# A change to a kernel

A Trainium2 kernel in raw Bass. Each change is traced through the code before it is run; then its result is given, and at the end why.

## The inputs

From the reference program:

~~~python
D_MODEL = 1024
BATCH = 1
SEQ = 512
DEPTH = 2
CHUNK = 64
D_MIX = 2 * D_MODEL
D_BRANCH = D_MIX // 4
EPS = 1e-6
SWA_HEADS = 8
SWA_KV_HEADS = 2
SWA_HEAD_DIM = D_BRANCH // SWA_HEADS
WINDOW = 128
WINDOW_CHUNKS = WINDOW // CHUNK
ROPE_THETA = 500000.0
ROPE_DIM = SWA_HEAD_DIM // 4
GLA_HEADS = 4
GLA_KEY_DIM = D_BRANCH // 2 // GLA_HEADS
GLA_VAL_DIM = D_BRANCH // GLA_HEADS
GLA_GATE_RANK = 16
GLA_GATE_TAU = 16.0
SSD_HEADS = 8
SSD_HEAD_DIM = D_BRANCH // SSD_HEADS
SSD_GROUPS = 2
SSD_STATE = 128
SSD_CONV = 4
SSD_CONV_CH = D_BRANCH + 2 * SSD_GROUPS * SSD_STATE
MLSTM_HEADS = 4
MLSTM_HEAD_DIM = D_BRANCH // MLSTM_HEADS
MLSTM_CONV = 4
SWA_COLS = [D_BRANCH, SWA_KV_HEADS * SWA_HEAD_DIM, SWA_KV_HEADS * SWA_HEAD_DIM, D_BRANCH]
GLA_COLS = [GLA_HEADS * GLA_KEY_DIM, GLA_HEADS * GLA_KEY_DIM, D_BRANCH, D_BRANCH, GLA_GATE_RANK]
SSD_COLS = [SSD_CONV_CH, SSD_HEADS, D_BRANCH]
IN_SPLITS = SWA_COLS + GLA_COLS + SSD_COLS + MLSTM_COLS
N_IN = sum(IN_SPLITS)
~~~

The reference program's inputs, by name, type and shape:

~~~text
x: float32 [1, 512, 1024]
c: float32 [1, 1024]
positions: int32 [1, 512]
norm_g: float32 [2, 1024]
w_ada: float32 [2, 1024, 3072]
b_ada: float32 [2, 3072]
w_in: float32 [2, 1024, 6944]
swa_sinks: float32 [2, 8]
gla_w_gate: float32 [2, 16, 256]
gla_b_gate: float32 [2, 256]
gla_norm_g: float32 [2, 128]
ssd_conv_w: float32 [2, 4, 1024]
ssd_conv_b: float32 [2, 1024]
ssd_dt_bias: float32 [2, 8]
ssd_a_log: float32 [2, 8]
ssd_d: float32 [2, 8]
ssd_norm_g: float32 [2, 512]
mlstm_conv_w: float32 [2, 4, 1024]
mlstm_conv_b: float32 [2, 1024]
mlstm_i_bias: float32 [2, 4]
mlstm_f_bias: float32 [2, 4]
mlstm_norm_g: float32 [2, 512]
w_out: float32 [2, 2048, 1024]
final_g: float32 [1024]
~~~

## The kernel

This version passes the check below. Parts that the changes do not touch are left out, as marked.

~~~python
from contextlib import ExitStack
import numpy as np
import concourse.bass as bass
from concourse import mybir
F32 = mybir.dt.float32
F32R = mybir.dt.float32r
I32 = mybir.dt.int32
U8 = mybir.dt.uint8
ALU = mybir.AluOpType
ACT = mybir.ActivationFunctionType
AX_X = mybir.AxisListType.X
P = 128
D_MODEL = 1024
SEQ = 512
DEPTH = 2
EPS = 1e-6
KT_IN = D_MODEL // P
C = 128
NC = SEQ // C
D_BRANCH = 512
BT = D_BRANCH // P
NB = 8
WIN = 64
ROPE_THETA = 500000.0
ROPE_DIM = 16
LEVELS = [64, 32, 16, 8, 4, 2, 1]
IN_SPLITS = [512, 128, 128, 512, 256, 256, 512, 512, 16, 1024, 8, 512, 512, 512, 512, 4, 4, 512, 512]
IN_NAMES = ["aq", "ak", "av", "az", "gq", "gk", "gv", "gz", "lr", "xbc", "dt", "cz",
            "mq", "mk", "mv", "mi", "mf", "mo", "mz"]
IN_OFF = dict(zip(IN_NAMES, np.cumsum([0] + IN_SPLITS[:-1]).tolist()))
ORDER = ["m", "c", "g", "a"]
Y_TILE = {"m": 0, "c": 4, "g": 8, "a": 12}
Y_ROW = {"a": 0, "g": 512, "c": 1024, "m": 1536}
N_EARLY = 12
R_DT, R_I, R_LR, R_F = 0, 32, 64, 96
T_C, T_R, T_R2, T_ACS = 0, 32, 64, 96
COL = {}
_n = 0
for _name, _w in [("norm_g", 8), ("b_ada", 24), ("gla_b", 2), ("gla_g", 1), ("ssd_g", 4), ("m_g", 4),
                  ("conv_b", 16), ("conv_w", 64), ("ssd_d", 4), ("gate_b", 1), ("a_log", 1), ("sinks", 8)]:
    COL[_name] = _n
    _n += _w
N_COLS = _n
TILE_W = 1024
RING = 4
SPLIT_RING = 3
ADA_NEXT, ADA_ALL = 8, 12
def between(steps, fill):
    out, n = [], 0
    for i, s in enumerate(steps):
        out.append(s)
        want = (i + 1) * len(fill) // len(steps)
        out += fill[n:want]
        n = want
    return out
def make_schedule():
    def proj(name, n=4):
        return [("proj", name, t) for t in range(n)]
    s = [("modulate",), ("proj", "gate", 0), ("rows",), ("proj", "ak", 0),
         ("proj", "av", 0), ("rope", "ak", 0), ("proj", "mq", 0), ("av",)]
    s += proj("mq")[1:] + proj("mk") + [("ada", j) for j in range(ADA_NEXT, ADA_ALL)] + [("vtok", "mv")]
    s += [("ada_col", j) for j in range(ADA_NEXT, ADA_ALL)]
    mo, mz, xs, bc, cz = (proj(n) for n in ("mo", "mz", "xs", "bc", "cz"))
    s += [("tok",), mo[0], ("mk_tok",), ("m_qk", 0), mo[1], ("m_state", 0), ("m_decay", 0), xs[0], ("m_state", 1), mo[2],
          ("m_qk", 1), xs[1], ("m_state", 2), ("m_decay", 1), mo[3], ("m_num", 0), xs[2], ("m_qk", 2), mz[0],
          ("m_decay", 2), xs[3], ("m_num", 1), mz[1], ("m_qk", 3), bc[0], ("m_decay", 3), ("m_square", 0), mz[2],
          ("m_num", 2), ("m_square", 1), bc[1], ("m_norm", 0), mz[3], ("m_num", 3), ("m_square", 2), bc[2],
          ("m_norm", 1), cz[0], ("m_square", 3), bc[3], ("m_norm", 2), cz[1], ("m_norm", 3), cz[2], cz[3]]
    gq, gk, gz, aq, az = proj("gq", 2), proj("gk", 2), proj("gz"), proj("aq"), proj("az")
    s += [("c_cb", 0), ("c_cb", 1), ("c_x", 0), ("c_x", 1), ("c_x", 2), ("c_x", 3), gq[0], ("c_b", 0), ("c_b", 1),
          ("c_decay", 0), ("c_decay", 1), gq[1], ("c_state", 0), ("c_state", 1), ("c_state", 2),
          ("c_decay", 2), ("c_decay", 3), gk[0], ("c_y", 0), ("c_decay", 4), ("c_decay", 5), ("c_y", 1),
          ("c_decay", 6), ("c_decay", 7), gk[1], ("c_square", 0), ("c_y", 2), ("c_y", 3), ("c_norm", 0),
          ("c_square", 1), gz[0], ("c_norm", 1), ("g_gate",), ("g_scan",), ("vtok", "gv"), ("g_decay",), ("g_diag",),
          gz[1], ("g_ktok",), ("g_prep", 0), gz[2], ("g_state", 0), ("g_state", 1), ("g_state", 2)]
    fill = [[gz[3]], [aq[0]], [("rope", "aq", 0), aq[1]], [("rope", "aq", 1), aq[2]], [("rope", "aq", 2), aq[3]],
            [("rope", "aq", 3), az[0]], []]
    for i in range(len(LEVELS)):
        s += ([("g_prep", i + 1)] if i + 1 < len(LEVELS) else []) + [("g_level", i)] + fill[i] + [("g_merge", i)]
    s += [az[1], ("g_out", 0), ("g_out", 1), ("g_out", 2), ("g_out", 3), az[2], ("g_norm", 0), ("g_norm", 1),
          ("y_split", 0), az[3], ("g_norm", 2), ("g_norm", 3), ("y_split", 1)]
    o1 = [[("outa", j), ("out1", j)] for j in range(8)]
    s += [("outa", 0), ("outa", 1), ("a_s", 0), ("out1", 0), ("outa", 2), ("a_s", 1), ("out1", 1), ("a_pt", 0),
          ("out1", 2)]
    s += [("a_s", 2), ("a_pv", 0), ("a_pt", 1)] + o1[3] + [("a_s", 3), ("a_pv", 1)] + o1[4] + [("a_pt", 2)] + o1[5]
    s += [("a_pv", 2), ("a_pt", 3)] + o1[6] + [("a_pv", 3)] + o1[7]
    s += [("out2", j) for j in range(8)] + [("square",)]
    out, n = [], 0
    for step in s:
        out.append(step)
        if step[0] in ("outa", "out1") or step[0] == "out2" and step[1] % 2:
            n += 1
            out += [("ada", n - 8)] if 0 <= n - 8 < ADA_NEXT else []
            out += [("ada_col", n - 9)] if 0 <= n - 9 < ADA_NEXT else []
    s = out
    return s
SCHEDULE = make_schedule()
def tiles_of(step):
    kind = step[0]
    one = {"square": 1, "ada": 0, "ada_col": 1, "proj": 1, "av": 1, "rope": 1, "m_qk": 2, "m_decay": 2, "m_state": 2, "m_num": 2,
           "c_cb": 1, "c_x": 1, "c_b": 1, "c_state": 1, "c_decay": 1, "c_norm": 1, "g_ktok": 2, "g_gate": 2,
           "g_state": 1, "g_level": 2, "g_out": 1, "a_s": 2, "a_pt": 2, "a_pv": 1, "out1": 0, "out2": 1,
           "tok": 3, "mk_tok": 3, "vtok": 4, "m_norm": 1, "g_norm": 1, "g_diag": 4, "c_y": 3,
           "modulate": 0, "rows": 0, "y_split": 0, "g_prep": 0, "g_scan": 0, "m_square": 0, "c_square": 0, "g_decay": 0, "g_merge": 0}
    if kind == "outa":
        return [("out1", step[1], 0)]
    return [step + (i,) for i in range(one[kind])]
TILE = {}
# ... lines 109 to 111 left out
def weights_of(step):
    kind, arg = step[0], step[1:]
    if kind == "proj":
        return [arg]
    if kind == "vtok":
        return [(arg[0], q) for q in range(4)]
    if kind in ("outa", "out1"):
        return [("o1", arg[0], int(kind == "out1"))]
    if kind == "out2" and arg[0] % 2 == 0:
        return [("o2", arg[0] // 2)]
    return []
SPLITS = [w for s in SCHEDULE for w in weights_of(s)]
SPLIT_NO = {w: i for i, w in enumerate(SPLITS)}
WIDTH = {("o1", j, 1): 512 for j in range(8)}
USED_BY = {}
# ... lines 127 to 132 left out
        USED_BY[_w] = {"mv": ("vtok", _w[0], 3), "gv": ("vtok", _w[0], 3), "o1": ("out1", _w[1], 0),
                       "o2": ("out2", 2 * _w[1] + 1, 0)}.get(_w[0], ("proj",) + _w + (0,))
def releases(step):
    if step[0] == "out2":
        return [("o2", step[1] // 2)] if step[1] % 2 else []
    return weights_of(step)
def next_splits(step):
    n = [SPLIT_NO[w] + SPLIT_RING for w in releases(step)]
    n = [i if i < len(SPLITS) else None for i in n]
    return [i for i in n[:-1] if i is not None], [i for i in n[-1:] if i is not None]
GATE_SLAB_BEFORE = {5: 8, 7: 9, 9: 10, 11: 11}
LAST_PROJ = max(i for i, w in enumerate(SPLITS) if w[0] not in ("o1", "o2"))
NEXT_SLAB_BEFORE = {LAST_PROJ + (8 if j < 2 else 11) + j: j for j in range(ADA_NEXT)}
Y_SLOT = [10, 11, 12, 13, 14, 15, 4, 5, 6, 7, 8, 9, 0, 1, 2, 3]
def order_of(kinds):
    seen = [s[1:] for s in SCHEDULE if s[0] == "proj" and s[1] in kinds]
    return {k: i for i, k in enumerate(seen)}
CONV_NAMES = ("mq", "mk", "xs", "bc")
SILUS = order_of(CONV_NAMES + ("mz", "cz", "gz", "az"))
CONVS = order_of(CONV_NAMES)
CONV_TILE = {("xs", t): t for t in range(4)} | {("bc", t): 4 + t for t in range(4)} \
    | {("mq", t): 8 + t for t in range(4)} | {("mk", t): 12 + t for t in range(4)}
Z_OF = {"mz": "m", "cz": "c", "gz": "g", "az": "a"}
ROPES = {("ak", 0): 0} | {("aq", t): 1 + t for t in range(4)}
TWO_PI = 2.0 * np.pi
PI_HI = 6.28125
PI_MID = float(np.float32(np.floor((TWO_PI - PI_HI) * 2 ** 21) / 2 ** 21))
PI_LO = float(np.float32(TWO_PI - PI_HI - PI_MID))
ROUND = 12582912.0
PI_CLIP = 3.1415925
def bcast(ap, n):
    shape = list(ap.shape)
    return ap.unsqueeze(len(shape)).broadcast_to(shape + [n])
def mid_bcast(ap, n):
    p, a = ap.shape
    return ap.unsqueeze(1).broadcast_to([p, n, a])
def build(nc, xT_in, c_in, pos_in, cols_in, wgate_in, final_in, ada_first_in, ada_next_in, ada_gate_in, b_first_in, weights, consts_in, masks_in, x_kept, out):
    ctx = ExitStack()
    with ctx:
        def sb(name, shape, dt=F32):
            return ctx.enter_context(nc.sbuf_tensor(name, shape, dt))
# ... lines 174 to 176 left out
        assert nc.sbuf_base >= arena_at + 4 * arena_size
        def placed(name, at, shape, dt=F32):
            return nc.alloc_sbuf_tensor_at(name, shape, dt, offset=arena_at + 4 * at)
        xT = placed("xT", at_x, [P, KT_IN, SEQ])
        hT_hi = placed("hT_hi", at_x, [P, KT_IN, SEQ], F32R)
# ... lines 182 to 186 left out
        y_hi = placed("y_hi", at_r1 + 4096, [P, 16, SEQ], F32R)
        ring = sb("ring", [P, RING, TILE_W])
        w_hi = sb("w_hi", [P, SPLIT_RING, TILE_W], F32R)
        w_lo = sb("w_lo", [P, SPLIT_RING, TILE_W], F32R)
        ident = sb("ident", [P, P])
        ones = sb("ones", [P, P])
        causal = sb("causal", [P, P])
        rot = sb("rot", [P, P])
# ... lines 195 to 200 left out
        neg = sb("neg", [1, WIN])
        cols = sb("cols", [P, N_COLS])
        ccol = sb("ccol", [P, KT_IN])
        mod = sb("mod", [P, 24])
        factor = sb("factor", [P, KT_IN])
        small = sb("small", [P, 64])
        half_b = small[:, 0:16]
        half_mg = small[:, 16:20]
        neg_sinks = small[:, 20:28]
        a_col = small[0:8, 28:29]
        final_g = small[:, 32:40]
        scr_in = sb("scr_in", [P, 2, SEQ + 4])
        scr_acc = sb("scr_acc", [P, 2, SEQ])
# ... lines 214 to 226 left out
        r2 = sb("r2", [P, 4, SEQ])
        def cut(at, *shape):
            n = int(np.prod(shape))
            v = r1[:, at:at + n]
            if len(shape) == 2:
                v = v.rearrange("p (a b) -> p a b", a=shape[0])
            if len(shape) == 3:
                v = v.rearrange("p (a b c) -> p a b c", a=shape[0], b=shape[1])
            return v
        banks = [ctx.enter_context(nc.psum_tensor(f"bank{i}", [P, 512], F32)) for i in range(NB)]
        m_q, m_k, m_v = cut(0, 4, SEQ), cut(2048, 4, SEQ), cut(4096, NC, 512)
        m_kw, m_cs = cut(6144, 3, 512), cut(7680, 3, 512)
        m_w, m_pt, m_qw = cut(9216, 2, SEQ), cut(10240, 2, SEQ), cut(11264, 2, SEQ)
        m_em, m_ad, m_ns = cut(12288, 2, SEQ), cut(13312, SEQ), cut(13824, 3, 4)
        m_max = dtm[32:36, :]
        av_t = cut(12288, SEQ)
        ada_gate = cut(4096, ADA_ALL - ADA_NEXT, 2048)
        ada_next = placed("ada_next", at_h, [P, 2, 2048])
        ada_first = [placed("ada_first", at_y, [P, 4, 2048])[:, i, :] for i in range(4)] \
            + [cut(4096 + i * 2048, 2048) for i in range(4)]
        def ada_slab(j):
            return ada_next[:, j % 2, :] if j < ADA_NEXT else ada_gate[:, j - ADA_NEXT, :]
        def ada_count(j):
            return (j if j < ADA_NEXT else j - ADA_ALL) + ADA_ALL - ADA_NEXT + 1
        col_bank = banks[(TILE[("square", 0)][0] + 1) % NB]
        sum_bank = banks[TILE[("square", 0)][0]]
        m_o = yT[:, 12:16, :]
        g_q, g_k, g_v = cut(0, 2, SEQ), cut(1024, 2, SEQ), cut(2048, NC, 512)
        g_o = cut(0, 4, SEQ)
        c_x = yT[:, 8:12, :]
        c_b, c_c = r2[:, 0:2, :], r2[:, 2:4, :]
        c_xdt, c_xdd = cut(4096, NC, 512), cut(6144, 3, 512)
        c_bt, c_cb = cut(7680, 2, 384), cut(8448, 2, SEQ)
        c_sqs = cut(6144, 4, SEQ)
        c_ss, c_l = cut(9472, 3, 512), cut(11008, 4, SEQ)
        c_e2, c_tmp = cut(13056, SEQ), cut(13568, SEQ)
        g_att, g_b = cut(4096, 4, SEQ), cut(6144, 1024)
        g_g, g_d = cut(7168, 2, 1024), cut(9216, 1024)
        g_kt, g_s = cut(10240, 2, 384), cut(11008, 3, 512)
        g_qb, g_dec = cut(12544, 1024), cut(13568, 2, NC)
        g_sqs = cut(7168, 4, SEQ)
        a_q = r2
        a_p, a_pt, a_st = cut(0, 2, 1024), cut(2048, 2, 1024), cut(13600, 2, 40)
        masks_f = cut(2048, len(LEVELS), 64)
        layer = []
        def sem(name):
            s = ctx.enter_context(nc.semaphore(name))
            layer.append(s)
            return s
        bank_full = [sem(f"bank_full{i}") for i in range(NB)]
        bank_read = [sem(f"bank_read{i}") for i in range(NB)]
        w_in = [sem(f"w_in{i}") for i in range(RING)]
        ada_gate_w = [sem(f"ada_gate_w{i}") for i in range(ADA_ALL - ADA_NEXT)]
        ada_next_w = [sem(f"ada_next_w{i}") for i in range(2)]
        w_hi_ready, w_lo_ready, w_used = sem("w_hi_ready"), sem("w_lo_ready"), sem("w_used")
        x_back, ada_sum = sem("x_back"), sem("ada_sum")
        y_hi_ready, y_ready = sem("y_hi_ready"), sem("y_ready")
        layer_in = sem("layer_in")
# ... lines 285 to 287 left out
        sum_ready = sem("sum_ready")
        h_hi_ready, a_log_exp = sem("h_hi_ready"), sem("a_log_exp")
        conv_acc, conv_tanh, silu_out = sem("conv_acc"), sem("conv_tanh"), sem("silu_out")
        rope_cos, rope_out = sem("rope_cos"), sem("rope_out")
# ... lines 292 to 299 left out
        once = ctx.enter_context(nc.semaphore("once"))
        once_pos = ctx.enter_context(nc.semaphore("once_pos"))
        once_slab = ctx.enter_context(nc.semaphore("once_slab"))
        once_x, once_sq = ctx.enter_context(nc.semaphore("once_x")), ctx.enter_context(nc.semaphore("once_sq"))
        once_ada = [ctx.enter_context(nc.semaphore(f"once_ada{j}")) for j in range(ADA_NEXT)]
        once_sum, once_col = ctx.enter_context(nc.semaphore("once_sum")), ctx.enter_context(nc.semaphore("once_col"))
        once_ones = ctx.enter_context(nc.semaphore("once_ones"))
        x_stored = ctx.enter_context(nc.semaphore("x_stored"))
        once_d = ctx.enter_context(nc.semaphore("once_d"))
        once_v = ctx.enter_context(nc.semaphore("once_v"))
        once_ang = ctx.enter_context(nc.semaphore("once_ang"))
        once_a = ctx.enter_context(nc.semaphore("once_a"))
        out_done = ctx.enter_context(nc.semaphore("out_done"))
        def square_of(j):
            return r2[:, 1 + (j - 1) % 3 if j else 0, :]
        def bank(key):
            return banks[TILE[key][0]]
        def full(eng, key):
            b, n = TILE[key]
            eng.wait_ge(bank_full[b], n + 1)
        def was_read(eng, key):
            b, n = TILE[key]
            eng.wait_ge(bank_read[b], n + 1)
        def used(eng, w):
            by = USED_BY[w]
            if isinstance(by, tuple):
                full(eng, by)
            else:
                eng.wait_ge(w_used, by)
        def silu_done(eng, name, t):
            eng.wait_ge(silu_out, SILUS[(name, t)] + 1)
        def merged(eng):
            for par in range(2):
                was_read(eng, ("g_level", len(LEVELS) - 1, par))
        def vacant(eng, key):
            b, n = TILE[key]
            if n:
                eng.wait_ge(bank_read[b], n)
        class Line:
            def __init__(self, eng, own):
                self.eng, self.own, self.count, self.last = eng, own, {}, None
            def sum_slab(self, dve, w, signal):
                half = TILE_W
                for i in range(KT_IN // 2):
                    for at in (0, half):
                        k, acc = (at // half) * KT_IN // 2 + i, w[:, at:at + 256]
                        if i == 0:
                            self.did(dve.tensor_scalar(acc, acc, ccol[:, k:k + 1], None, ALU.mult))
                        else:
                            self.did(dve.scalar_tensor_tensor(acc, w[:, k * 256:(k + 1) * 256], ccol[:, k:k + 1],
                                                              acc, ALU.mult, ALU.add))
                    self.settle()
                self.did(dve.tensor_tensor(w[:, 0:256], w[:, 0:256], w[:, half:half + 256], ALU.add), signal)
            def did(self, ins, signal=None):
                s = self.own if signal is None else signal
                ins.then_inc(s, 1)
                self.count[s.name] = self.count.get(s.name, 0) + 1
                self.last = (s, self.count[s.name])
            def read(self, ins, key):
                b, n = TILE[key]
                ins.then_inc(bank_read[b], 1)
                self.last = (bank_read[b], n + 1)
            def settle(self):
                if self.last:
                    self.eng.wait_ge(*self.last)
        with nc.Block() as block:
            @block.sync
            def _(sp):
                for dst, src in ((scr_t[:, 1, :].bitcast(I32), pos_in), (invf[:, :], consts_in[:, 896:898]),
                                 (ccol[:, :], c_in)):
                    sp.dma_start(dst, src).then_inc(once_pos, 16)
                sp.dma_start(xT[:, :, :], xT_in).then_inc(once_x, 16)
                for j in range(ADA_NEXT):
                    sp.dma_start(ada_first[j], ada_first_in[j]).then_inc(once_ada[j], 16)
                loads = [(small[:, 0:16], b_first_in), (final_g, final_in),
                         (ident[:, :], consts_in[:, 0:128]), (causal[:, :], consts_in[:, 128:256]),
                         (rot[:, :], consts_in[:, 256:384]), (reset[:, :], consts_in[:, 384:896]),
                         (dtm[T_ACS:T_ACS + 8, :], consts_in[T_ACS:T_ACS + 8, 898:1410]), (masks_f, masks_in)]
                for dst, src in loads:
                    sp.dma_start(dst, src).then_inc(once, 16)
                sp.wait_ge(once_x, 16)
                for t in range(KT_IN):
                    sp.dma_start(x_kept[:, t, :], xT[:, t, :]).then_inc(x_stored, 16)
                sp.wait_ge(once, 16 * len(loads))
                sp.sem_inc(once_v, 1)
            @block.tensor
            def _(pe):
                pe.wait_ge(once_ones, 1)
                for t in range(KT_IN):
                    pe.wait_ge(once_sq, t + 1)
                    pe.matmul(sum_bank[:, :], ones[:, :], hT[:, t, :], start=(t == 0), stop=(t == KT_IN - 1))\
                        .then_inc(once_sum, 1)
                for j in range(ADA_NEXT):
                    pe.wait_ge(once_slab, j + 1)
                    for t in range(2):
                        pe.matmul(col_bank[:, 2 * j + t:2 * j + t + 1], ada_first[j][:, t * P:(t + 1) * P], ones[:, 0:1],
                                  start=True, stop=True).then_inc(once_col, 1)
            @block.gpsimd
            def _(pool):
                pool.memset(ones[:, :], 1.0).then_inc(once_ones, 1)
                pool.memset(eps[:, :], EPS).then_inc(once_ones, 1)
                pool.memset(neg[:, :], -1.0e30)
                pool.memset(scr_in[:, :, :], 0.0)
                pool.memset(rows[:, :], 0.0)
                pool.memset(kdup[:, :, :], 0.0)
                pool.memset(v_off[:, :, :], 0.0)
            @block.vector
            def _(dve):
# ... lines 408 to 411 left out
                v.settle()
                v.did(dve.tensor_scalar(ang, r, invf[:, 0:1], None, ALU.mult))
                v.settle()
                both = ((0.0, r1[:, 0:512], r1[:, 1024:1536]), (0.25, r1[:, 512:1024], r1[:, 1536:2048]))
                for quarter, dst, k in both:
                    v.did(dve.tensor_scalar(k, ang, 1.0 / TWO_PI, quarter, ALU.mult, ALU.add))
                for x in (ROUND, -ROUND):
                    v.settle()
                    for quarter, dst, k in both:
                        v.did(dve.tensor_scalar(k, k, x, None, ALU.add))
                for part in (PI_HI, PI_MID, PI_LO):
                    v.settle()
                    for quarter, dst, k in both:
                        v.did(dve.scalar_tensor_tensor(dst, k, -part, ang if part == PI_HI else dst,
                                                       ALU.mult, ALU.add))
                v.settle()
                for quarter, dst, k in both:
                    v.did(dve.tensor_scalar(dst, dst, quarter * TWO_PI, PI_CLIP, ALU.add, ALU.min))
                v.settle()
                for quarter, dst, k in both:
                    v.did(dve.tensor_scalar(dst, dst, -PI_CLIP, None, ALU.max))
                v.settle()
                dve.sem_inc(once_ang, 1)
                dve.wait_ge(once_a, 3 + KT_IN)
                for j in range(ADA_NEXT):
                    dve.wait_ge(once_ada[j], 16)
                    v.sum_slab(dve, ada_first[j], once_slab)
                dve.wait_ge(once_v, 1)
                v.did(dve.tensor_copy(levelmask[:, :, :].rearrange("p i (c b) -> p i c b", c=NC),
                                      masks_f.unsqueeze(2).broadcast_to([P, len(LEVELS), NC, 64])))
                dve.wait_ge(once_col, 2 * ADA_NEXT)
                v.did(dve.tensor_tensor(mod[:, 0:16], col_bank[:, 0:16], small[:, 0:16], ALU.add))
            @block.scalar
            def _(act):
                act.wait_ge(once_pos, 48)
                th = small[:, 52:60]
                act.activation(th, ccol[:, :], ACT.Tanh, scale=0.5).then_inc(once_a, 1)
                act.wait_ge(once_a, 1)
                act.activation(th, th, ACT.Copy, bias=1.0).then_inc(once_a, 1)
                act.wait_ge(once_a, 2)
                for t in range(KT_IN):
                    act.activation(ccol[:, t:t + 1], ccol[:, t:t + 1], ACT.Copy, scale=th[:, t:t + 1])\
                        .then_inc(once_a, 1)
                act.wait_ge(once_a, 2 + KT_IN)
                act.activation(ccol[:, :], ccol[:, :], ACT.Copy, scale=0.5).then_inc(once_a, 1)
                act.wait_ge(once_x, 16)
                for t in range(KT_IN):
# ... lines 459 to 465 left out
        with nc.Fori(0, DEPTH) as l:
            with nc.Block() as block:
                @block.sync
                def _(sp):
                    sp.dma_start(cols[:, :], cols_in[bass.ds(l, 1)].rearrange("a p n -> (a p) n"))\
                        .then_inc(layer_in, 16)
                    sp.dma_start(wgate, wgate_in[bass.ds(l, 1)].rearrange("a p n -> (a p) n"))\
                        .then_inc(layer_in, 16)
                    for i, w in enumerate(SPLITS):
                        if i in GATE_SLAB_BEFORE:
                            j = GATE_SLAB_BEFORE[i] - ADA_NEXT
                            sp.dma_start(ada_gate[:, j, :], ada_gate_in[bass.ds(l, 1), j].rearrange("a p n -> (a p) n"))\
                                .then_inc(ada_gate_w[j], 16)
                        if i in NEXT_SLAB_BEFORE:
                            j = NEXT_SLAB_BEFORE[i]
                            if j >= 2:
                                full(sp, ("ada_col", j - 2, 0))
                            sp.dma_start(ada_next[:, j % 2, :],
                                         ada_next_in[bass.ds(l, 1), j].rearrange("a p n -> (a p) n"))\
                                .then_inc(ada_next_w[j % 2], 16)
                        if i == LAST_PROJ + SPLIT_RING + RING:
                            sp.wait_ge(x_stored, 16 * KT_IN)
                            used(sp, SPLITS[LAST_PROJ])
                            sp.sem_clear(x_stored)
                            sp.dma_start(xT[:, :, :], x_kept).then_inc(x_back, 16)
                        if i >= RING:
                            sp.wait_ge(w_lo_ready, i - RING + 1)
                        n = WIDTH.get(w, TILE_W)
                        src = weights[bass.ds(l, 1), i, :, 0:n].rearrange("a p n -> (a p) n")
                        sp.dma_start(ring[:, i % RING, 0:n], src).then_inc(w_in[i % RING], 16)
                    for j in range(KT_IN):
                        was_read(sp, ("out2", j, 0))
                        sp.dma_start(x_kept[:, j, :], xT[:, j, :]).then_inc(x_stored, 16)
                @block.tensor
                def _(pe):
                    def end(mm, key):
                        mm.then_inc(bank_full[TILE[key][0]], 1)
                    def split_tile(w):
                        i = SPLIT_NO[w]
                        pe.wait_ge(w_lo_ready, i + 1)
                        return [t[:, i % SPLIT_RING, :] for t in (w_hi, w_lo)]
                    def product(o, a, b, start, stop):
                        pe.matmul(o, a[0], b[0], start=start, stop=False)
                        pe.matmul(o, a[0], b[1], start=False, stop=False)
                        return pe.matmul(o, a[1], b[0], start=False, stop=stop)
                    for step in SCHEDULE:
                        kind, arg = step[0], step[1:]
                        keys = tiles_of(step)
                        for key in keys[:1]:
                            vacant(pe, key)
                        o = bank(keys[0]) if keys else None
                        if kind == "square":
                            pe.wait_ge(squares_sum, KT_IN - 2)
                            pe.matmul(sum_bank[:, :], ones[:, :], r2[:, 0, :], start=True, stop=False)
                            pe.wait_ge(squares, KT_IN)
                            pe.matmul(sum_bank[:, :], ones[:, :], square_of(KT_IN - 1), start=False, stop=True)\
                                .then_inc(sum_ready, 1)
                        elif kind == "ada_col":
                            pe.wait_ge(ada_sum, ada_count(arg[0]))
                            for t in range(2):
                                mm = pe.matmul(o[:, t:t + 1], ada_slab(arg[0])[:, t * P:(t + 1) * P], ones[:, 0:1],
                                               start=True, stop=True)
                            end(mm, keys[0])
                        elif kind == "proj":
                            w = split_tile(arg)
                            for k in range(KT_IN):
                                if arg[0] == "gate":
                                    pe.wait_ge(h_ready, k + 1)
                                mm = product(o[:, :], [x[:, k * P:(k + 1) * P] for x in w],
                                             [x[:, k, :] for x in (hT_hi, hT_lo)], k == 0, k == KT_IN - 1)
                            end(mm, keys[0])
                        elif kind == "rope":
                            i = ROPES[arg]
# ... lines 539 to 600 left out
                        elif kind == "m_state":
# ... lines 602 to 609 left out
                            for h in range(4):
                                hd = slice(h * P, (h + 1) * P)
                                mm = pe.matmul(bank(keys[1])[:, h:h + 1], m_kw[:, p, hd], ones[:, 0:1],
                                               start=True, stop=True)
                            end(mm, keys[1])
                        elif kind == "m_num":
# ... lines 616 to 630 left out
                            d = bank(keys[1])
                            pe.matmul(d[:, :], ones[:, :], m_pt[:, h % 2, :], start=True, stop=False)
                            for p in range(1, NC):
                                tk = slice(p * P, (p + 1) * P)
# ... lines 635 to 637 left out
                        elif kind == "m_norm":
                            pe.wait_ge(m_sq, arg[0] + 1)
                            end(pe.matmul(o[:, :], ones[:, :], m_k[:, arg[0], :], start=True, stop=True), keys[0])
                        elif kind == "c_cb":
                            g = arg[0]
# ... lines 643 to 841 left out
                def _(act):
                    a = Line(act, act_order)
                    def apply(out, in_, func, **kw):
                        return act.activation(out, in_, func, **kw)
                    def split(i):
                        n = WIDTH.get(SPLITS[i], TILE_W)
                        act.wait_ge(w_in[i % RING], 16 * (i // RING + 1))
                        if i >= SPLIT_RING:
                            used(act, SPLITS[i - SPLIT_RING])
                        a.did(apply(w_hi[:, i % SPLIT_RING, 0:n], ring[:, i % RING, 0:n], ACT.Copy), w_hi_ready)
# ... lines 852 to 1076 left out
                def _(pool):
                    q = Line(pool, pool_order)
                    def split(i):
                        n = WIDTH.get(SPLITS[i], TILE_W)
                        pool.wait_ge(w_hi_ready, i + 1)
                        at = i % SPLIT_RING
                        q.did(pool.tensor_tensor(w_lo[:, at, 0:n], ring[:, i % RING, 0:n],
                                                 w_hi[:, at, 0:n].bitcast(F32), ALU.subtract), w_lo_ready)
                    for step in SCHEDULE:
                        kind, arg = step[0], step[1:]
                        keys = tiles_of(step)
                        q.settle()
                        for i in next_splits(step)[0] + (list(range(SPLIT_RING)) if kind == "modulate" else []):
                            split(i)
                        if kind == "rope":
# ... lines 1092 to 1141 left out
                            def first(v):
                                return v.rearrange("p (n b) -> p n b", b=2 * b)[:, :, 0:b]
# ... lines 1144 to 1165 left out
                            q.did(pool.tensor_tensor(r2[:, 0, :], r2[:, 0, :], square_of(j), ALU.add), squares_sum)
                        for i in next_splits(step)[1]:
                            split(i)
                @block.vector
                def _(dve):
                    v = Line(dve, vec_order)
                    def col(name, i=0):
                        return cols[:, COL[name] + i:COL[name] + i + 1]
                    def chunks(ap):
                        return ap.rearrange("p (a b) -> p a b", a=NC)
                    v.did(dve.reciprocal(scr_t[:, 1, :], scr_t[:, 0, :]))
                    dve.wait_ge(layer_in, 32)
                    v.did(dve.tensor_scalar(half_b, cols[:, COL["conv_b"]:COL["conv_b"] + 16], 0.5, None, ALU.mult))
                    v.did(dve.tensor_scalar(half_mg, cols[:, COL["m_g"]:COL["m_g"] + 4], 0.5, None, ALU.mult))
                    v.did(dve.tensor_scalar(neg_sinks, cols[:, COL["sinks"]:COL["sinks"] + 8], -1.0, None, ALU.mult))
                    dve.wait_ge(a_log_exp, 1)
                    v.did(dve.tensor_scalar(a_col, small[0:8, 29:30], -1.0, None, ALU.mult))
                    for step in SCHEDULE:
                        kind, arg = step[0], step[1:]
                        keys = tiles_of(step)
                        v.settle()
                        o = bank(keys[0]) if keys else None
                        if kind == "ada":
                            j = arg[0]
                            if j < ADA_NEXT:
                                dve.wait_ge(ada_next_w[j % 2], 16 * (j // 2 + 1))
                            else:
                                dve.wait_ge(ada_gate_w[j - ADA_NEXT], 16)
                            v.sum_slab(dve, ada_slab(j), ada_sum)
                        elif kind == "ada_col":
                            i = arg[0]
                            full(dve, keys[0])
                            v.read(dve.tensor_tensor(mod[:, 2 * i:2 * i + 2], o[:, 0:2],
                                                     cols[:, COL["b_ada"] + 2 * i:COL["b_ada"] + 2 * i + 2], ALU.add),
                                   keys[0])
                        elif kind == "modulate":
                            v.did(dve.scalar_tensor_tensor(factor[:, :], mod[:, 8:16], 1.0,
                                                           cols[:, COL["norm_g"]:COL["norm_g"] + 8], ALU.add, ALU.mult))
                            v.settle()
                            for t in range(KT_IN + 1):
                                if t < KT_IN:
                                    v.did(dve.scalar_tensor_tensor(hT[:, t, :], xT[:, t, :], factor[:, t:t + 1],
                                                                   scr_t[:, 1, :], ALU.mult, ALU.mult), x_scaled)
                                if t:
                                    dve.wait_ge(h_hi_ready, t)
                                    v.did(dve.scalar_tensor_tensor(hT_lo[:, t - 1, :], hT[:, t - 1, :], mod[:, t - 1:t],
                                                                   hT_hi[:, t - 1, :].bitcast(F32),
                                                                   ALU.add, ALU.subtract), h_ready)
                        elif kind == "proj" and arg[0] == "gate":
                            full(dve, keys[0])
                            v.read(dve.tensor_scalar(gate_x[:, :], o[:, :], col("gate_b"), None, ALU.add), keys[0])
                            v.settle()
                        elif kind == "proj" and arg in SILUS:
                            name, t = arg
                            u = SILUS[arg]
                            was_read(dve, keys[0])
                            acc = scr_acc[:, u % 2, :]
                            if arg in CONVS:
                                i, ch = CONVS[arg], CONV_TILE[arg]
                                src = scr_in[:, i % 2, :]
                                v.did(dve.tensor_scalar(acc, src[:, 0:SEQ], col("conv_w", 4 * ch),
                                                        half_b[:, ch:ch + 1], ALU.mult, ALU.add))
                                for k in range(1, 4):
                                    v.settle()
                                    v.did(dve.scalar_tensor_tensor(acc, src[:, k:k + SEQ], col("conv_w", 4 * ch + k),
                                                                   acc, ALU.mult, ALU.add),
                                          conv_acc if k == 3 else None)
                                dst = {"mq": m_q[:, t, :], "mk": m_k[:, t, :], "xs": c_x[:, t, :],
                                       "bc": r2[:, t, :]}[name]
                                dve.wait_ge(conv_tanh, i + 1)
                            else:
                                dst = yT[:, Y_TILE[Z_OF[name]] + t, :]
                            v.did(dve.scalar_tensor_tensor(dst, scr_t[:, u % 2, :], 1.0, acc, ALU.add, ALU.mult),
                                  silu_out)
                        elif kind == "rows":
# ... lines 1241 to 1243 left out
                            ig = gate_x[R_I:R_I + 4, :]
                            mprev = small[32:36, 48:52]
                            v.did(dve.scalar_tensor_tensor(dtm[0:8, :], gate_x[R_DT:R_DT + 8, :], 0.0, ln[0:8, :],
                                                           ALU.max, ALU.add))
# ... lines 1248 to 1252 left out
                            v.did(dve.tensor_tensor_scan(b, reset[32:36, :], lf, 0.0, ALU.mult, ALU.add))
                            v.did(dve.tensor_scalar(da, dtm[0:8, :], a_col, None, ALU.mult))
                            v.settle()
                            v.did(dve.tensor_tensor_scan(rows[T_ACS:T_ACS + 8, :], reset[0:8, :], da, 0.0,
# ... lines 1257 to 1263 left out
                        elif kind == "rope":
# ... lines 1265 to 1273 left out
                            else:
                                for g in range(2):
                                    half = slice(64 * g, 64 * g + 64)
                                    v.did(dve.tensor_tensor(kdup[half, g, WIN:], dst[half, :], w[half, :], ALU.add))
                                v.settle()
                                v.did(dve.tensor_copy(kdup[64:128, 0, WIN:], kdup[0:64, 0, WIN:]))
# ... lines 1280 to 1297 left out
                        elif kind == "m_qk":
# ... lines 1299 to 1303 left out
                            v.settle()
                            v.did(dve.tensor_scalar(w, w, 0.0, None, ALU.min), m_exp_in)
                        elif kind == "m_decay":
                            h = arg[0]
# ... lines 1308 to 1337 left out
                        elif kind == "m_norm":
# ... lines 1339 to 1341 left out
                            v.settle()
                            v.did(dve.scalar_tensor_tensor(m_q[:, h, :], m_q[:, h, :], half_mg[:, h:h + 1],
                                                           m_k[:, h, :], ALU.mult, ALU.mult))
                            v.settle()
# ... lines 1346 to 1364 left out
                        elif kind == "c_decay":
# ... lines 1366 to 1372 left out
                            v.settle()
                            v.did(dve.tensor_scalar(w, w, 0.0, None, ALU.min), c_exp_in)
                        elif kind == "c_y":
                            t = arg[0]
# ... lines 1377 to 1448 left out
                            def second(x):
                                return x.rearrange("p (n b) -> p n b", b=2 * b)[:, :, b:2 * b]
# ... lines 1451 to 1486 left out
                            v.did(dve.tensor_tensor(st[:, 16:24], cols[:, COL["sinks"]:COL["sinks"] + 8],
                                                    st[:, 8:16], ALU.add), a_max)
# ... lines 1489 to 1513 left out
        with nc.Block() as block:
            @block.vector
            def _(dve):
                dve.reciprocal(scr_t[:, 1, :], scr_t[:, 0, :]).then_inc(vec_order, 1)
                dve.wait_ge(vec_order, 1)
                for t in range(KT_IN):
                    dve.scalar_tensor_tensor(hT[:, t, :], xT[:, t, :], final_g[:, t:t + 1], scr_t[:, 1, :],
                                             ALU.mult, ALU.mult).then_inc(x_scaled, 1)
            @block.sync
            def _(sp):
                for t in range(KT_IN):
                    sp.wait_ge(x_scaled, t + 1)
                    sp.dma_start(out[:, t, :], hT[:, t, :]).then_inc(out_done, 16)
                sp.wait_ge(x_stored, 16 * KT_IN)
                sp.wait_ge(out_done, 16 * KT_IN)
def constants():
    c = np.zeros((P, 1410), np.float32)
# ... lines 1531 to 1550 left out
def feature_tiles(w):
    k, n = w.shape[0] // P, w.shape[1] // P
    return w.reshape(k, P, n, P).transpose(2, 1, 0, 3).reshape(n, P, k * P)
def pack_ada(w_ada):
    t = w_ada.reshape(DEPTH, KT_IN, P, ADA_ALL, 256).transpose(0, 3, 2, 1, 4).reshape(DEPTH, ADA_ALL, P, 2 * TILE_W)
    return (np.ascontiguousarray(t[0, :ADA_NEXT]),
            np.ascontiguousarray(np.concatenate([t[1:, :ADA_NEXT], np.zeros_like(t[:1, :ADA_NEXT])])),
            np.ascontiguousarray(t[:, ADA_NEXT:]))
# ... lines 1559 to 1563 left out
        for at, name, n in ((R_DT, "dt", 8), (R_I, "mi", 4), (R_F, "mf", 4), (R_LR, "lr", 16)):
# ... lines 1565 to 1586 left out
    def put(name, v):
        out[:, :, COL[name]:COL[name] + v.shape[2]] = v
    def per_feature(v):
        return v.reshape(DEPTH, -1, P).transpose(0, 2, 1)
# ... lines 1591 to 1598 left out
    for at, name in ((0, "ssd_conv_w"), (32, "mlstm_conv_w")):
# ... lines 1600 to 1612 left out
    ada_first, ada_next, ada_gate = pack_ada(a["w_ada"])
# ... lines 1614 to 1628 left out
def program(nc, arrays):
    aps = [nc.dram_tensor(f"in_{k}", v.shape, mybir.dt.from_np(v.dtype), kind="ExternalInput").ap()
           for k, v in arrays.items()]
    out = nc.dram_tensor("out", (P, KT_IN, SEQ), F32, kind="ExternalOutput").ap()
    x_kept = nc.dram_tensor("x_kept", (P, KT_IN, SEQ), F32, kind="Internal").ap()
    build(nc, *aps, x_kept, out)
def kernel(**inputs):
    import concourse.bacc as bacc
    from concourse.bass_utils import run_bass_kernel_spmd
    arrays = host_arrays(inputs)
    nc = bacc.Bacc("TRN2", target_bir_lowering=False, num_devices=1)
    program(nc, arrays)
    r = run_bass_kernel_spmd(nc, [{f"in_{k}": v for k, v in arrays.items()}], core_ids=[0])
    y = r.results[0]["out"]
    return np.ascontiguousarray(y.transpose(1, 0, 2).reshape(D_MODEL, SEQ).T)[None]
~~~

## The check

Each version is built for the chip and then run in the instruction-level simulator with its race detector on. The run must end, and the outputs must be finite and agree with the reference within bounds. A version can fail by a data race, a semaphore race, a deadlock, NaN or inf, wrong values, a read of memory that it has not written, or a refusal by the build. The simulator fills memory that was never written with NaN and refuses most reads of bytes that still belong to an earlier tile. The race detector takes semaphore waits and drains, with what follows from them, as order. Queue order serves between TensorE's matmuls and transposes, except in the row-tile case below; on another engine it does not order a compute instruction's write after an earlier compute instruction's read, whatever the distance. It also counts as data races, when nothing orders them, two engines on one PSUM bank and 32-partition quadrant, reads included; two matmuls from different row tiles of one tiling mode into one bank and quadrant; and two Pool instructions in which different Q7 cores both read or both write the same 16 partitions, the cores being counted from each operand's start partition. A wait on an engine's compute instruction covers its earlier compute instructions. Most reads of SBUF or PSUM bytes last written under another tensor's name are refused, padding included.

## Change 1, to the kernel above

~~~diff
--- before.py
+++ after.py
@@ -45,6 +45,7 @@
 RING = 4
 SPLIT_RING = 3
 ADA_NEXT, ADA_ALL = 8, 12
+ADA_AFTER = [7, 8, 10, 11, 13, 14, 16, 17]
 def between(steps, fill):
     out, n = [], 0
     for i, s in enumerate(steps):
@@ -90,8 +91,8 @@
         out.append(step)
         if step[0] in ("outa", "out1") or step[0] == "out2" and step[1] % 2:
             n += 1
-            out += [("ada", n - 8)] if 0 <= n - 8 < ADA_NEXT else []
-            out += [("ada_col", n - 9)] if 0 <= n - 9 < ADA_NEXT else []
+            out += [("ada", j) for j in range(ADA_NEXT) if ADA_AFTER[j] == n]
+            out += [("ada_col", j) for j in range(ADA_NEXT) if ADA_AFTER[j] + 2 == n]
     s = out
     return s
 SCHEDULE = make_schedule()
@@ -142,7 +143,7 @@
     return [i for i in n[:-1] if i is not None], [i for i in n[-1:] if i is not None]
 GATE_SLAB_BEFORE = {5: 8, 7: 9, 9: 10, 11: 11}
 LAST_PROJ = max(i for i, w in enumerate(SPLITS) if w[0] not in ("o1", "o2"))
-NEXT_SLAB_BEFORE = {LAST_PROJ + (8 if j < 2 else 11) + j: j for j in range(ADA_NEXT)}
+NEXT_SLAB_BEFORE = {LAST_PROJ + (ADA_AFTER[j] if j < 2 else ADA_AFTER[j - 2] + 4): j for j in range(ADA_NEXT)}
 Y_SLOT = [10, 11, 12, 13, 14, 15, 4, 5, 6, 7, 8, 9, 0, 1, 2, 3]
 def order_of(kinds):
     seen = [s[1:] for s in SCHEDULE if s[0] == "proj" and s[1] in kinds]
@@ -244,8 +245,13 @@
         ada_next = placed("ada_next", at_h, [P, 2, 2048])
         ada_first = [placed("ada_first", at_y, [P, 4, 2048])[:, i, :] for i in range(4)] \
             + [cut(4096 + i * 2048, 2048) for i in range(4)]
+        ada_acc = cut(12288, 4, 256)
         def ada_slab(j):
             return ada_next[:, j % 2, :] if j < ADA_NEXT else ada_gate[:, j - ADA_NEXT, :]
+        def two_sums(j):
+            if j < ADA_NEXT:
+                return ada_acc[:, 2 * (j % 2), :], ada_acc[:, 2 * (j % 2) + 1, :]
+            return ada_slab(j)[:, 0:256], ada_slab(j)[:, TILE_W:TILE_W + 256]
         def ada_count(j):
             return (j if j < ADA_NEXT else j - ADA_ALL) + ADA_ALL - ADA_NEXT + 1
         col_bank = banks[(TILE[("square", 0)][0] + 1) % NB]
@@ -338,18 +344,18 @@
         class Line:
             def __init__(self, eng, own):
                 self.eng, self.own, self.count, self.last = eng, own, {}, None
-            def sum_slab(self, dve, w, signal):
-                half = TILE_W
+            def sum_slab(self, dve, w, acc, signal):
                 for i in range(KT_IN // 2):
-                    for at in (0, half):
-                        k, acc = (at // half) * KT_IN // 2 + i, w[:, at:at + 256]
+                    for half in range(2):
+                        k = half * KT_IN // 2 + i
+                        w_k = w[:, k * 256:(k + 1) * 256]
                         if i == 0:
-                            self.did(dve.tensor_scalar(acc, acc, ccol[:, k:k + 1], None, ALU.mult))
+                            self.did(dve.tensor_scalar(acc[half], w_k, ccol[:, k:k + 1], None, ALU.mult))
                         else:
-                            self.did(dve.scalar_tensor_tensor(acc, w[:, k * 256:(k + 1) * 256], ccol[:, k:k + 1],
-                                                              acc, ALU.mult, ALU.add))
+                            self.did(dve.scalar_tensor_tensor(acc[half], w_k, ccol[:, k:k + 1], acc[half],
+                                                              ALU.mult, ALU.add))
                     self.settle()
-                self.did(dve.tensor_tensor(w[:, 0:256], w[:, 0:256], w[:, half:half + 256], ALU.add), signal)
+                self.did(dve.tensor_tensor(acc[0], acc[0], acc[1], ALU.add), signal)
             def did(self, ins, signal=None):
                 s = self.own if signal is None else signal
                 ins.then_inc(s, 1)
@@ -435,7 +441,7 @@
                 dve.wait_ge(once_a, 3 + KT_IN)
                 for j in range(ADA_NEXT):
                     dve.wait_ge(once_ada[j], 16)
-                    v.sum_slab(dve, ada_first[j], once_slab)
+                    v.sum_slab(dve, ada_first[j], (ada_first[j][:, 0:256], ada_first[j][:, TILE_W:TILE_W + 256]), once_slab)
                 dve.wait_ge(once_v, 1)
                 v.did(dve.tensor_copy(levelmask[:, :, :].rearrange("p i (c b) -> p i c b", c=NC),
                                       masks_f.unsqueeze(2).broadcast_to([P, len(LEVELS), NC, 64])))
@@ -479,11 +485,11 @@
                         if i in NEXT_SLAB_BEFORE:
                             j = NEXT_SLAB_BEFORE[i]
                             if j >= 2:
-                                full(sp, ("ada_col", j - 2, 0))
+                                sp.wait_ge(ada_sum, ada_count(j - 2))
                             sp.dma_start(ada_next[:, j % 2, :],
                                          ada_next_in[bass.ds(l, 1), j].rearrange("a p n -> (a p) n"))\
                                 .then_inc(ada_next_w[j % 2], 16)
-                        if i == LAST_PROJ + SPLIT_RING + RING:
+                        if i == LAST_PROJ + SPLIT_RING + RING - 1:
                             sp.wait_ge(x_stored, 16 * KT_IN)
                             used(sp, SPLITS[LAST_PROJ])
                             sp.sem_clear(x_stored)
@@ -523,7 +529,7 @@
                         elif kind == "ada_col":
                             pe.wait_ge(ada_sum, ada_count(arg[0]))
                             for t in range(2):
-                                mm = pe.matmul(o[:, t:t + 1], ada_slab(arg[0])[:, t * P:(t + 1) * P], ones[:, 0:1],
+                                mm = pe.matmul(o[:, t:t + 1], two_sums(arg[0])[0][:, t * P:(t + 1) * P], ones[:, 0:1],
                                                start=True, stop=True)
                             end(mm, keys[0])
                         elif kind == "proj":
@@ -1175,11 +1181,6 @@
                         return ap.rearrange("p (a b) -> p a b", a=NC)
                     v.did(dve.reciprocal(scr_t[:, 1, :], scr_t[:, 0, :]))
                     dve.wait_ge(layer_in, 32)
-                    v.did(dve.tensor_scalar(half_b, cols[:, COL["conv_b"]:COL["conv_b"] + 16], 0.5, None, ALU.mult))
-                    v.did(dve.tensor_scalar(half_mg, cols[:, COL["m_g"]:COL["m_g"] + 4], 0.5, None, ALU.mult))
-                    v.did(dve.tensor_scalar(neg_sinks, cols[:, COL["sinks"]:COL["sinks"] + 8], -1.0, None, ALU.mult))
-                    dve.wait_ge(a_log_exp, 1)
-                    v.did(dve.tensor_scalar(a_col, small[0:8, 29:30], -1.0, None, ALU.mult))
                     for step in SCHEDULE:
                         kind, arg = step[0], step[1:]
                         keys = tiles_of(step)
@@ -1191,7 +1192,9 @@
                                 dve.wait_ge(ada_next_w[j % 2], 16 * (j // 2 + 1))
                             else:
                                 dve.wait_ge(ada_gate_w[j - ADA_NEXT], 16)
-                            v.sum_slab(dve, ada_slab(j), ada_sum)
+                            if 2 <= j < ADA_NEXT:
+                                full(dve, ("ada_col", j - 2, 0))
+                            v.sum_slab(dve, ada_slab(j), two_sums(j), ada_sum)
                         elif kind == "ada_col":
                             i = arg[0]
                             full(dve, keys[0])
@@ -1211,6 +1214,11 @@
                                     v.did(dve.scalar_tensor_tensor(hT_lo[:, t - 1, :], hT[:, t - 1, :], mod[:, t - 1:t],
                                                                    hT_hi[:, t - 1, :].bitcast(F32),
                                                                    ALU.add, ALU.subtract), h_ready)
+                            v.did(dve.tensor_scalar(half_b, cols[:, COL["conv_b"]:COL["conv_b"] + 16], 0.5, None, ALU.mult))
+                            v.did(dve.tensor_scalar(half_mg, cols[:, COL["m_g"]:COL["m_g"] + 4], 0.5, None, ALU.mult))
+                            v.did(dve.tensor_scalar(neg_sinks, cols[:, COL["sinks"]:COL["sinks"] + 8], -1.0, None, ALU.mult))
+                            dve.wait_ge(a_log_exp, 1)
+                            v.did(dve.tensor_scalar(a_col, small[0:8, 29:30], -1.0, None, ALU.mult))
                         elif kind == "proj" and arg[0] == "gate":
                             full(dve, keys[0])
                             v.read(dve.tensor_scalar(gate_x[:, :], o[:, :], col("gate_b"), None, ALU.add), keys[0])
~~~

### Trace

1. Hunks in order.
 - `ADA_AFTER` is a new list of eight trip counts.
 - `make_schedule` places `("ada", j)` at n = `ADA_AFTER[j]` and its `ada_col` two trips later.
 - `NEXT_SLAB_BEFORE` gets new weight indices.
 - `ada_acc = cut(12288, 4, 256)` is a new r1 area, and `two_sums` picks accumulators.
 - `sum_slab` takes an accumulator pair; the prologue call passes slab slices.
 - The sync engine waits on `ada_sum` instead of the `ada_col` bank, and the x reload moves one weight earlier.
 - PE `ada_col` reads `two_sums(j)[0]`.
 - Five DVE preparations (`half_b`, `half_mg`, `neg_sinks`, the `a_log_exp` wait, `a_col`) move behind `modulate`.
 - DVE `ada` gains a `full` wait on `ada_col` j-2.

2. Schedule. n counts 8 outa, 8 out1 and 4 odd out2, so it ends at 20. The ada steps fall at 7, 8, 10, 11, 13, 14, 16, 17 and the ada_col steps at 9, 10, 12, 13, 15, 16, 18, 19. All 16 are emitted, each once. At n=10 the order is ada 2, then ada_col 1; at n=13 ada 4, then ada_col 3; at n=16 ada 6, then ada_col 5. The tile count is unchanged. `square` remains the last tile, and the banks come from `TILE`; its construction is left out.

3. Does the count on `ada_sum` still match? `ada_count(8)` = 8-12+4+1 = 1, `ada_count(11)` = 4, `ada_count(0)` = 5, `ada_count(7)` = 12. The gate slabs come first in the schedule, then 0 to 7 in order, with one increment per `sum_slab`. The counts agree.

4. Arithmetic of `sum_slab`. k = half*8//2 + i gives 0..3 for half 0 and 4..7 for half 1. For a gate slab, `acc[0]` is columns 0:256 (k=0) and `acc[1]` is 1024:1280 (k=4), the same columns the old code scaled in place. For j < 8, i=0 writes `ada_acc` before i=1 reads it, with `self.settle()` after each pair. The two halves use separate accumulators, so within a pair nothing depends. The last add follows the settle of trip i=3. All operands start at partition 0, so the Trainium skill's hang rule for two SBUF inputs in different quadrants has no case here.

5. Slab overwrite. May the DMA for slab 2 land while the slot is still read? Formerly PE read the slab's first 256 columns, hence `full(ada_col j-2)`. Now PE reads `ada_acc`, and the slab's readers are DVE's multiplies only. The last multiply is settled before the add that increments `ada_sum`, and `sp.wait_ge(ada_sum, ada_count(j - 2))` follows that add. A wait on it covers the earlier reads. For slab 2 the value is 5, raised by ada 0. Closed.

6. `ada_next_w` increments. Slab j is issued after ada j-2, which itself waited for 16*(j//2) on the same semaphore. So two DMAs on one semaphore never overlap, which the Trainium skill's DMA page names as the hazard of a shared count. Closed by the same wait.

7. Accumulator reuse. Slots are j%2: j=0 and 2 use `ada_acc` rows 0 and 1, j=1 and 3 rows 2 and 3. May DVE in ada 2 overwrite row 0 while PE's ada_col 0 reads it? `full(dve, ("ada_col", j - 2, 0))` waits for that matmul's bank. The `end` sits on the second of the two matmuls, so both reads are covered. Program order agrees: ada_col 0 is at n=9 and ada 2 at n=10; for j=7, ada_col 5 is at 16 and ada 7 at 17. No wait points forward, so no cycle arises.

8. Who else owns r1 words 12288..13312? `y_hi` occupies 4096 + 16*512, ending at 12288 exactly. `a_p` and `a_pt` end at 4096, and `a_st` starts at 13600. Earlier owners are `av_t`, `m_em`, `c_e2`, `g_s` (to 12544) and `g_qb` (12544..13568). The first write is ada 0, after outa 3. By then DVE has passed steps a_s 0 to 2, where its line ending in `a_max` works on the scores of a_s. PE instructions for a_s come after all g_level and g_out matmuls. A wait on them covers those earlier PE reads, as the check states. The waits inside the a_s and g steps are left out, so Pool and ACT use of `g_qb` can be judged only through the g_out, g_norm, y_split chain that precedes. The next layer's `av_t` and `m_em` come in another pass through the Block. The name remains r1, so no read across names arises.

9. New slab positions relative to L = `LAST_PROJ`: j=0 at L+7, 1 at L+8, then L+11, 12, 14, 15, 17, 18. The keys are distinct, and the weights end at L+20. Is `at_h` free at L+7? The x reload at L+6 first does `used(sp, SPLITS[LAST_PROJ])`, meaning the last projection has read its operands, and that comes on sync before slab 0. Thus slab 0 still comes behind that wait. The lines placing tensors at `at_h` are left out, but the size 2*2048 = 8*512 fits an hT tensor, whose readers are projections.

10. x reload at L+6. `xT` shares `at_x` with `hT_hi`; the PE wait precedes the DMA as before. The `x_stored` wait of 128 and the clear stay together. By then weights to L+5 are issued, and the last projection needs only L. No hang.

11. Can sync block what DVE needs? Before weight L+11 it waits for ada 0 at n=7. Step n needs weight L+n; step 7's release splits L+10. Weights to L+10 are already issued, and slab 0 was issued before L+7. The middle case is slab 4 before L+14, waiting for ada 2 at n=10, whose release needs L+13. The last is slab 7 before L+18, waiting for ada 5 at n=14, whose release needs L+17. ada 7 at n=17 needs slab 7, and sync reaches L+18 with splits only up to L+13. No cycle.

12. Moved DVE preparations. `layer_in` is still awaited before the loop, so `cols` is there. The step's `v.settle()` now waits for the reciprocal, which `modulate` reads. `a_col` is first read in `rows`, `half_b` in the proj mq steps and `half_mg` in `m_norm`, all later and behind a step settle. `neg_sinks` has its readers in left-out lines; the attention steps come far later. `a_log_exp` was formerly required before any `x_scaled`, so ACT's increment cannot depend on modulate; waiting later cannot hang. `mod` is not touched by the move.

13. PE operand legality: `ada_acc` row 0 sliced 128 wide by `ones[:, 0:1]`, both F32 in SBUF. `ada_col` order against `square` is unchanged, as is `mod[:, 2i:2i+2]`.

14. Weighing. No certain fault was found on the printed lines. The riskiest new access is DVE's write to `ada_acc` over old `g_qb` and `g_s` words and over rows still read by PE. The second part is closed by `full(dve, ("ada_col", j - 2, 0))`, the first by the attention scores that DVE handles earlier. The forecast is a pass, with the left-out waits as the remaining doubt.

Verdict before the run: it passes the check (chance of passing: 88 in 100).

### Result

The version passed the check.

## Why change 1 passed

A near version failed with a data race:

~~~text
RaceCondition: Single-core race (core 0)
WRITE(ada_next_57) without proper synchronization with prior op READ(hT_lo_52) which is PE instruction #1734, but this WRITE is only synchronized with PE instructions through #1730. The current op is SDMA packets on HWDGE queue of SP (qSPDynamicHW) engines 0,1,2,3,4,5,6,7,8,9,10,11,12,13,14,15 (#95 on engine 0).
Prior Instruction I-2977 :  PE Matmult out=[dt.float32@bank0_set:[[512, 128], [1, 512]]] in=[dt.float32r@hT_lo_52_set:[[4096, 128], [1, 512]], dt.float32r@w_hi_set:[[3072, 128], [1, 128]]] start_tensor_calc=False stop_tensor_calc=False tile_size=(128, 128) tile_position=(0, 0) 
[cut]
~~~

From that version to this one:

~~~diff
--- before.py
+++ after.py
@@ -490,5 +490,5 @@
                                          ada_next_in[bass.ds(l, 1), j].rearrange("a p n -> (a p) n"))\
                                 .then_inc(ada_next_w[j % 2], 16)
-                        if i == LAST_PROJ + SPLIT_RING + RING:
+                        if i == LAST_PROJ + SPLIT_RING + RING - 1:
                             sp.wait_ge(x_stored, 16 * KT_IN)
                             used(sp, SPLITS[LAST_PROJ])
~~~

The easiest break was slab 0 overwriting `hT_lo` before the last projection had read it. `ADA_AFTER[0] = 7` puts the slab 0 DMA before weight `LAST_PROJ + 7`, and slab 0 itself has no wait: `if j >= 2:` skips it.

The first wait on the sync queue that reaches the last projection is `used(sp, SPLITS[LAST_PROJ])` in the x reload. The near version kept that reload at `LAST_PROJ + SPLIT_RING + RING`, which is 3 + 4 = 7 past `LAST_PROJ`. Within one trip the slab test comes first, so the DMA was issued ahead of the wait. The preceding trip's `sp.wait_ge(w_lo_ready, i - RING + 1)` covers splits through `LAST_PROJ + 2`, whose slot implies only projection `LAST_PROJ - 1`. The message agrees: the write to `ada_next_57` was ordered after PE instructions through #1730, while `hT_lo_52` was read by #1734.

With `- 1` the reload falls at `LAST_PROJ + 6`, one trip before slab 0, and weights through `LAST_PROJ + 5` are already issued, so the wait can end. In the kernel before the change the reload was at 7 and slab 0 at 8, so the same wait protected it. The rule comes from the check: a write and another access to the same bytes that nothing orders are a data race.

On a chip. No chip run of this version is shown, and a pass in the simulator leaves that open.

The trace in hindsight. Step 9 decided it: the x reload's wait at `LAST_PROJ + 6` precedes slab 0 at `LAST_PROJ + 7`. It guessed the `at_h` overlap from size, since the placing lines are left out; the near message confirms that `ada_next` covers `hT_lo`. Step 14 ranked the `ada_acc` reuse as riskiest, but the near run shows the slab order was the narrow place.

One step is incomplete. Step 8, "Earlier owners are `av_t`, `m_em`, `c_e2`, `g_s`", omits `c_l`, which spans 11008 to 13056 and also overlaps `ada_acc`. That step and the `neg_sinks` readers in step 12 rested on left-out lines; the pass leaves no race there in the simulator.

To carry over. When a prefetch DMA is moved earlier in an issue loop and has no wait of its own, find the wait that frees its target and check that it still comes first, including the order of the tests within one trip.
